# Two transformer layers with attention, spatial gating, expert lookup, retention and feed-forward

A Trainium2 kernel in raw Bass, and a series of changes to it. Each change is traced through the code, then its result is given.

Weight tiles are streamed by DMA into four slots; the scalar engine makes the high part of each tile, the pool engine makes the low part, and the tensor engine forms each product from three matmuls. Results land in eight PSUM banks, mostly in the bank given by the tile number modulo 4, and the scalar or vector engine reads them out, applies gates and activations, and splits new activations into high and low parts. Each finished tile raises `tile_done`, and each evacuated tile raises `tile_evac`, which the `V` and `down` tiles do not count on; `tile_wait` holds the tensor engine until the tile four back in the same bank has been evacuated. SBUF buffers such as `T`, `SG` and `OT` are reused by successive stages. Semaphores raised by the producing instructions order the engines, and the vector engine also waits on its own `dve` count between dependent steps.

## The inputs

The reference program's inputs, by name, type and shape:

~~~text
x: float32 [1, 512, 1024]
c: float32 [1, 1024]
ctx: float32 [1, 256, 1024]
c_ctx: float32 [1024]
ada_w: float32 [1, 1024, 6144]
ada_b: float32 [1, 6144]
norm1_g: float32 [1, 1024]
norm2_g: float32 [1, 1024]
w_in: float32 [1, 1024, 4608]
na_rpb: float32 [1, 8, 15, 31]
gm_ln_g: float32 [1, 512]
gm_ws: float32 [1, 8, 128, 128]
gm_bs: float32 [1, 8, 128]
w_proj_a: float32 [1, 512, 1024]
w_proj_b: float32 [1, 512, 1024]
w_out: float32 [1, 1024, 1024]
peer_wq: float32 [1, 1024, 2048]
peer_keys: float32 [1, 8, 2, 128, 128]
peer_u: float32 [1, 16384, 1024]
peer_v: float32 [1, 16384, 1024]
final_g: float32 [1024]
norm_mix_2: float32 [1, 1024]
w_in_2: float32 [1, 1024, 5888]
att_sinks_2: float32 [1, 8]
ret_gn_gain_2: float32 [1, 1024]
w_att_o_2: float32 [1, 512, 1024]
w_ret_o_2: float32 [1, 1024, 1024]
w_out_2: float32 [1, 1024, 1024]
norm_ffn_2: float32 [1, 1024]
w_gate_2: float32 [1, 1024, 2816]
w_up_2: float32 [1, 1024, 2816]
w_down_2: float32 [1, 2816, 1024]
final_norm_2: float32 [1024]
~~~

## The kernel

This version passes the check below. Parts that the changes do not touch are left out, as marked.

~~~python
from contextlib import ExitStack
import concourse.bass as bass
from concourse import mybir
F32 = mybir.dt.float32
FR = mybir.dt.float32r
U32 = mybir.dt.uint32
ALU = mybir.AluOpType
ACT = mybir.ActivationFunctionType
AX_X = mybir.AxisListType.X
P = 128
D = 1024
KB = D // P
S = 512
TB = S // P
CTX = 256
R = 4
EPS = 1e-6
NEG = -1e30
HD = 64
NH = 8
SCALE = HD ** -0.5
DFF = 2816
FB = DFF // P
WIN = 14 * 64
PARTS = [("q", 4), ("k", 4), ("v", 4), ("gu", 4), ("gv", 4), ("gates", 16), ("pa", 4), ("pb", 4), ("out", 8),
         ("wq", 16), ("U", 128), ("V", 128), ("aq", 4), ("rq", 4), ("rk", 4), ("rv", 8), ("ak", 1), ("av", 1),
         ("rg", 8), ("ga2", 8), ("atto", 4), ("gr2", 8), ("reto", 8), ("out2", 8), ("gateup", 2 * FB), ("down", FB)]
G0 = {}
NT = 0
# ... lines 30 to 32 left out
COUNT = dict(PARTS)
K_FORM = {"V", "down"}
COLS = {}
# ... lines 36 to 40 left out
NCOL = _c
U_LEAD = 3
U_GATE = 16
U_TAIL = 32 - TB * U_LEAD - U_GATE
CONST0 = 64
MASKED = -3e38
class Tally:
    def __init__(self, start=0):
        self.n, self.reg, self.per = start, None, 0
    def add(self, k=1):
        self.n += k
        return self
    def at(self, back=0):
        return self.n - back if self.reg is None else self.reg * self.per + (self.n - back)
    def enter(self, reg, per):
        self.reg, self.per, self.first = reg, per, self.n
    def leave(self, times):
        assert self.n - self.first == self.per, (self.n - self.first, self.per)
        self.n, self.reg = self.first + self.per * times, None
def chain_loop(eng, tally, times, per, body):
    with eng.Fori(0, times) as i:
        tally.enter(i, per)
        body(i)
        tally.leave(times)
def build(nc, A, out):
    with ExitStack() as ctx:
        def sem(name):
            return ctx.enter_context(nc.semaphore(name))
        def allocator(stack):
            return lambda name, shape, dt=F32: stack.enter_context(nc.sbuf_tensor(name, shape, dt))
# ... lines 71 to 74 left out
        X = sb("X", [P, KB, S])
        HH = sb("HH", [P, KB, S], FR)
        HL = sb("HL", [P, KB, S], FR)
        T = sb("T", [P, KB, S])
        cols = sb("cols", [P, NCOL])
        mod = sb("mod", [P, 48, 2])
        gsc = sb("gsc", [P, 3, KB])
        ident = sb("ident", [P, P])
        ones = sb("ones", [P, P])
        iota = sb("iota", [P, P])
        eps = sb("eps", [P, 1])
        rms = sb("rms", [P, S])
        rstd = sb("rstd", [P, S])
        st = sb("st", [P, 24])
        bn = sb("bn", [P, TB, 6])
        m1 = ExitStack()
        a1 = allocator(m1)
        adaw = a1("adaw", [P, R, KB, P])
        YAH = a1("YAH", [P, 4, S], FR)
        YAL = a1("YAL", [P, 4, S], FR)
        s2 = ExitStack()
        a2 = allocator(s2)
        QT = a2("QT", [P, 4, S])
        KT = a2("KT", [P, 4, S + CTX])
        VV = a2("VV", [P, 6, S])
        s3 = ExitStack()
        a3 = allocator(s3)
        CX = a3("CX", [P, KB, CTX])
        CH = a3("CH", [P, KB, CTX], FR)
        CL = a3("CL", [P, KB, CTX], FR)
        cc = a3("cc", [P, KB, 2])
        scc = a3("scc", [P, KB, 2])
        s3.close()
        s3 = ExitStack()
        a3 = allocator(s3)
        E = a3("E", [P, 2, 2, WIN])
        PT = a3("PT", [P, 2, 6, P])
        wmask = a3("wmask", [P, HD])
        mx = a3("mx", [P, 2, 3])
        s3.close()
        s2.close()
        SS = T[:, 0:3, :].rearrange("p a b -> p (a b)").rearrange("p (u n) -> p u n", u=2)
        s2 = ExitStack()
        a2 = allocator(s2)
        SG = a2("SG", [P, 16, S])
        YBH = a2("YBH", [P, 4, S], FR)
        YBL = a2("YBL", [P, 4, S], FR)
        wsT = a2("wsT", [P, NH, P])
        bsb = a2("bsb", [P, 4, P])
        s2.close()
        UT = T[:, 0:4, :]
        GV = T[:, 4:8, :]
        MX = T[:, 4:8, :]
        m1.close()
        m1 = ExitStack()
        a1 = allocator(m1)
        GS = a1("GS", [P, 2, P, 64])
        actb = a1("actb", [P, 2, S])
        IT = a1("IT", [P, 3, S])
        GH = a1("GH", [P, S], FR)
        s2 = ExitStack()
        a2 = allocator(s2)
        small = a2("small", [P, 16, 16])
        tki = a2("tki", [P, 16, 16], U32)
        tkf = a2("tkf", [P, 16, 16])
        bv = a2("bv", [P, NH, 16])
        bp = a2("bp", [P, NH, 16], U32)
        bab = a2("bab", [P, 2, NH, 16], U32)
        babf = a2("babf", [P, 2, NH, 16])
        sel3 = a2("sel3", [P, 3, P])
        hs = a2("hs", [P, 2, NH])
        s2.close()
        s2 = ExitStack()
        a2 = allocator(s2)
        A1 = a2("A1", [P, 8, P], FR)
        A2 = a2("A2", [P, 8, P], FR)
        B1 = a2("B1", [P, 8, P], FR)
        s2.close()
        m1.close()
        QP = GS[:, 0, :, :].rearrange("p a b -> p (a b)").rearrange("p (n t) -> p n t", t=S)
        SC = GS[:, 1, :, :].rearrange("p a b -> p (a b)").rearrange("p (b n k) -> p b n k", b=TB, n=16)
        keysT = T[:, 0:4, :].rearrange("p a b -> p (a b)").rearrange("p (n k) -> p n k", k=P)
        cand = T[:, 0:4, :].rearrange("p a b -> p (a b)").rearrange("p (h a b) -> p h a b", h=NH, a=16)
        SSc = T[:, 4:8, :].rearrange("p a b -> p (a b)").rearrange("p (n k) -> p n k", k=P)
        m1 = ExitStack()
        a1 = allocator(m1)
        AJ = a1("AJ", [P, R, S])
        GJ = a1("GJ", [P, R, 8, 64])
        WH = a1("WH", [P, R, S], FR)
        WL = a1("WL", [P, R, S], FR)
        m1.close()
        m1 = ExitStack()
        a1 = allocator(m1)
        ATH = a1("ATH", [P, 4, S], FR)
        ATL = a1("ATL", [P, 4, S], FR)
        OT = a1("OT", [P, 8, S])
        s2 = ExitStack()
        a2 = allocator(s2)
        AQ = a2("AQ", [P, 4, S])
        RQ = a2("RQ", [P, 4, S])
        RK = a2("RK", [P, 4, S])
        RV = a2("RV", [P, 4, D])
        AK = a2("AK", [P, S])
        AV = a2("AV", [P, 4, P])
        s2.close()
        flat = T[:, :, :].rearrange("p a b -> p (a b)")
        AS = flat[:, 1024:1536].rearrange("p (u n) -> p u n", u=2)
        APT = flat[:, 1536:2048].rearrange("p (u k q) -> p u k q", u=2, k=2)
        alibi = flat[:, 2048:2304]
        amx = flat[:, 2304:2320].rearrange("p (u c) -> p u c", u=2)
        RSC = T[:, 5:7, :]
        DEC = T[:, 7, :]
        s2 = ExitStack()
        a2 = allocator(s2)
        RH = a2("RH", [P, 8, S], FR)
        RL = a2("RL", [P, 8, S], FR)
# ... lines 191 to 195 left out
        FH = a1("FH", [P, FB, S], FR)
        FL = a1("FL", [P, FB, S], FR)
        hid.close()
        bank = [ctx.enter_context(nc.psum_tensor(f"bank{b}", [P, S], F32)) for b in range(8)]
        act_dram = nc.dram_tensor("act_dram", (P, P, S), F32).ap()
        gate_dram = nc.dram_tensor("gate_dram", (8, P, P, 64), F32).ap()
# ... lines 202 to 282 left out
        def col(name, k, rows=slice(0, P)):
            a, b = COLS[name]
            return cols[rows, a + k:a + k + 1]
        def bc(ap, axis, n):
            dims = [list(x) for x in ap.ap]
            dims.insert(axis, [0, n])
            return bass.AP(tensor=ap.tensor, offset=ap.offset, ap=dims)
        def evac_before(g):
            return g if g <= G0["V"] else g - COUNT["V"]
        block = ctx.enter_context(nc.Block())
        @block.sync
        def _(sp):
            NCONST = 0
# ... lines 296 to 300 left out
            def load_ada(a, slot, peeled=False):
                if not peeled:
                    sp.wait_ge(ada_used, a - R + 1)
                sp.dma_start(adaw[:, slot, :, :].rearrange("p k c -> p (k c)"), A["ada"][a, :, :])\
                    .then_inc(ada_in[slot], 16)
            def load_w(g, slot, peeled=False):
                if not peeled:
                    sp.wait_ge(w_lo, g - R + 1)
                sp.dma_start(wraw[:, slot, :, :].rearrange("p k c -> p (k c)"), A["w"][g, :, :])\
                    .then_inc(w_in[slot], 16)
# ... lines 311 to 333 left out
            def store_g(b, buf):
                sp.wait_ge(g_evac, b * 16 + 16)
                sp.dma_start(gate_dram[b, :, :, :].rearrange("i j t -> i (j t)"),
                             GS[:, buf, :, :].rearrange("p j t -> p (j t)")).then_inc(g_out[buf], 16)
# ... lines 338 to 358 left out
            def load_ag(j, slot, peeled=False):
                if not peeled:
                    sp.wait_ge(pw_lo, j - R + 1)
                sp.dma_start(AJ[:, slot, :], act_dram[j, :, :]).then_inc(ag_in[slot], 16)
                sp.dma_start(GJ[:, slot, :, :], gate_dram[:, :, j, :].rearrange("b i t -> i b t"))\
                    .then_inc(ag_in[slot], 16)
# ... lines 365 to 384 left out
        def _(pool):
            def lo(g, slot):
                pool.wait_ge(w_hi, g + 1)
                nc.gpsimd.tensor_tensor(wlo[:, slot, :, :].rearrange("p k c -> p (k c)"),
                                        wraw[:, slot, :, :].rearrange("p k c -> p (k c)"),
                                        whi[:, slot, :, :].rearrange("p k c -> p (k c)").bitcast(F32),
                                        ALU.subtract).then_inc(w_lo, 1)
# ... lines 392 to 403 left out
            for pair in range(4):
                b = pair % 2
                if pair == 0:
                    pool.wait_ge(tile_evac, G0["gu"])
                    pool.wait_ge(n_lo, 2 * KB)
                if pair >= 2:
                    pool.wait_ge(at_masked, 8 * (pair - 1))
                for hh in range(2):
                    for r in range(2):
                        L = 15 * 127
# ... lines 414 to 427 left out
            los(G0["U"] + 4, G0["rg"] + 3 - (G0["U"] + 4))
            pool.wait_ge(tile_evac, evac_before(G0["rg"]))
            pool.dma_start(alibi, A["alibi"]).then_inc(alibi_in, 16)
            for h in range(4):
# ... lines 432 to 436 left out
        def _(act):
            def hi(g, slot, turns, peeled=False):
                act.wait_ge(w_in[slot], turns)
                if not peeled:
                    act.wait_ge(tile_done, g - R + 1)
                nc.scalar.activation(whi[:, slot, :, :].rearrange("p k c -> p (k c)"),
                                     wraw[:, slot, :, :].rearrange("p k c -> p (k c)"), ACT.Copy).then_inc(w_hi, 1)
            def ahead(g0, u, i=None):
                t = g0 + u + 3
                if i is None:
                    if t < NT:
                        hi(t, t % R, 16 * (t // R + 1), peeled=t < R)
                else:
                    hi(i * 4 + t, t % R, i * 16 + 16 * (t // R + 1))
            def tile_ready(g):
                act.wait_ge(tile_done, g + 1)
            norms = [0]
            done_blocks = [0]
            def norm_squares(src, width, ready=None):
                for kb in range(KB):
                    if kb == 0 and ready:
                        for s_, v_ in ready:
                            act.wait_ge(s_, v_)
                    nc.scalar.activation(T[:, kb, 0:width], src[:, kb, :], ACT.Square).then_inc(n_sq, 1)
            def norm_root(width):
                norms[0] += 1
                act.wait_ge(n_sum, norms[0])
                nc.scalar.activation(rms[:, 0:width], bank[4][:, 0:width], ACT.Sqrt, bias=eps[:, 0:1], scale=1.0 / D)\
                    .then_inc(n_root, 1)
# ... lines 466 to 514 left out
            for u in range(4):
                ahead(G0["gu"], u)
                tile_ready(G0["gu"] + u)
                if u == 0:
                    act.wait_ge(at_lo, 32)
                nc.scalar.activation(UT[:, u, :], bank[u][:, :], ACT.Gelu_apprx_tanh).then_inc(tile_evac, 1)
            for u in range(4):
                ahead(G0["gv"], u)
                tile_ready(G0["gv"] + u)
                nc.scalar.activation(GV[:, :, u * P:(u + 1) * P], bank[u][:, :].rearrange("p (b c) -> p b c", b=4),
                                     ACT.Gelu_apprx_tanh).then_inc(tile_evac, 1)
            act.wait_ge(gm_var, 4)
            nc.scalar.activation(st[:, 8:12], st[:, 4:8], ACT.Sqrt, bias=eps[:, 0:1]).then_inc(gm_root, 1)
            with act.Fori(0, 4) as i:
                for u in range(4):
                    ahead(G0["gates"], u, i)
                    tile_ready(i * 4 + (G0["gates"] + u))
                    nc.scalar.activation(SG[:, bass.ds(i * 4 + u, 1), :].rearrange("p o t -> p (o t)"),
                                         bank[u][:, :], ACT.Sigmoid).then_inc(tile_evac, 1)
            for b in range(4):
                act.wait_ge(gm_y, b + 1)
                nc.scalar.activation(YBH[:, b, :], MX[:, b, :], ACT.Copy).then_inc(gm_hi, 1)
            for u in range(8):
                ahead(G0["pa"], u)
# ... lines 539 to 565 left out
            def u_iteration(i):
                for u in range(4):
                    ahead(G0["U"], u, i)
                    act_tile(i * 4 + u, u, i * 32 + 16 * (u // 2))
# ... lines 570 to 607 left out
            def pw_tile(j, slot):
                act.wait_ge(pw, j + 1)
                nc.scalar.activation(WH[:, slot, :], AJ[:, slot, :], ACT.Copy).then_inc(pw_hi, 1)
# ... lines 611 to 634 left out
                b = n % 2
                nc.scalar.activation(APT[:, b, :, :].rearrange("p k q -> p (k q)"), bank[2 * b][:, 0:256], ACT.Copy)\
                    .then_inc(at_pt, 1)
            def at2_hi(n, it):
                act.wait_ge(at_av, it * 16 + (32 + n + 1))
                m, r, a = n // 8, n // 4 % 2, n % 4
                rr = slice(64 * r, 64 * r + 64)
                nc.scalar.activation(ATH[rr, bass.ds(it * 2 + m, 1), a * P:(a + 1) * P]
                                     .rearrange("p o q -> p (o q)"),
                                     bank[2 * (n % 2) + 1][rr, 256:384], ACT.Copy).then_inc(at_hi, 1)
            def at2_sink(n, it):
                act.wait_ge(at_masked, it * 16 + (32 + n + 1))
                m, r = n // 8, n // 4 % 2
                nc.scalar.activation(amx[:, n % 2, 3:4], amx[:, n % 2, 2:3], ACT.Exp).then_inc(at_exp, 1)
            with act.Fori(0, 2) as it:
                for n in range(16 + 2):
                    if n < 16:
                        at2_sink(n, it)
                        nc.scalar.activation(AS[:, n % 2, :], AS[:, n % 2, :], ACT.Exp, bias=amx[:, n % 2, 0:1],
                                             accum_out=amx[:, n % 2, 1:2]).then_inc(at_exp, 1)
                    if 1 <= n <= 16:
                        at2_evac(n - 1, it)
                    if n >= 2:
                        at2_hi(n - 2, it)
            for k in range(8):
                act.wait_ge(gn_cen, k + 1)
                if k == 0:
                    act.wait_ge(at_lo, 64)
                    act.wait_ge(r_pv, 16)
                nc.scalar.activation(T[:, k, :], OT[:, k, :], ACT.Square).then_inc(gn_sq, 1)
            for h in range(4):
                act.wait_ge(gn_var, h + 1)
                nc.scalar.activation(rst4[:, h, :], bank[4 + h][:, :], ACT.Sqrt, bias=eps[:, 0:1], scale=1.0 / 256)\
                    .then_inc(gn_root, 1)
            for k in range(8):
                ahead(G0["rg"], k)
                tile_ready(G0["rg"] + k)
                nc.scalar.activation(T[:, k, :], bank[(G0["rg"] + k) % R][:, :], ACT.Silu).then_inc(tile_evac, 1)
                act.wait_ge(rg_mul, k + 1)
                nc.scalar.activation(RH[:, k, :], T[:, k, :], ACT.Copy).then_inc(rg_hi, 1)
            for k in range(8):
                ahead(G0["ga2"], k)
                tile_ready(G0["ga2"] + k)
                act.wait_ge(rg_lo, k + 1)
                nc.scalar.activation(T[:, k, :], bank[(G0["ga2"] + k) % R][:, :], ACT.Sigmoid).then_inc(tile_evac, 1)
            for k in range(4):
                ahead(G0["atto"], k)
            for k in range(8):
                ahead(G0["gr2"], k)
                tile_ready(G0["gr2"] + k)
                if k == 0:
                    act.wait_ge(tile_evac, evac_before(G0["gr2"]))
                nc.scalar.activation(OT[:, k, :], bank[(G0["gr2"] + k) % R][:, :], ACT.Sigmoid).then_inc(tile_evac, 1)
            for k in range(8):
                ahead(G0["reto"], k)
                act.wait_ge(mg_m, KB + k + 1)
                if k == 0:
                    act.wait_ge(tile_done, G0["reto"])
                nc.scalar.activation(HH[:, k, :], T[:, k, :], ACT.Copy).then_inc(mg_hi, 1)
            for k in range(8):
                ahead(G0["out2"], k)
            norm_squares(X, S, ready=[(tile_evac, evac_before(G0["gateup"])), (mg_lo, 2 * KB)])
            norm_root(S)
            norm_apply(S, lambda kb: col("ffn2", kb), None, HH)
            def ffn_body(i, peeled):
                for u in range(4):
                    g = i * 4 + (G0["gateup"] + u)
                    ahead(G0["gateup"], u, i)
                    if u % 2 == 0:
                        tile_ready(g)
                        if not peeled:
                            act.wait_ge(ff_lo, i * 2 + (u // 2 - 1))
                        nc.scalar.activation(T[:, u // 2, :], bank[(G0["gateup"] + u) % R][:, :], ACT.Silu)\
                            .then_inc(tile_evac, 1)
                    else:
                        act.wait_ge(ff_mul, i * 2 + (u // 2 + 1))
                        nc.scalar.activation(FH[:, bass.ds(i * 2 + u // 2, 1), :].rearrange("p o t -> p (o t)"),
                                             T[:, u // 2, :], ACT.Copy).then_inc(tile_evac, 1)
            ffn_body(0, True)
            with act.Fori(1, FB // 2) as i:
                ffn_body(i, False)
            for k in range(FB):
                ahead(G0["down"], k)
            norm_squares(X, S, ready=[(res_done, 2)])
            norm_root(S)
            for kb in range(KB):
                done_blocks[0] += 1
                act.wait_ge(n_scaled, done_blocks[0])
                nc.scalar.activation(T[:, kb, :], T[:, kb, :], ACT.Identity, scale=col("fin2", kb))\
                    .then_inc(out_rdy, 1)
        @block.tensor
        def _(pe):
            def three(out_, ah, al, bh, bl, first, last, **kw):
                pe.matmul(out_, ah, bh, start=first, stop=False, **kw)
                pe.matmul(out_, ah, bl, start=False, stop=False, **kw)
                return pe.matmul(out_, al, bh, start=False, stop=last, **kw)
            def tile_wait(g, e):
                pe.wait_ge(w_lo, g + 1)
                pe.wait_ge(tile_evac, e - R + 1)
            def columns(g, slot, e, xh=HH, xl=HL, first=False):
                if first:
                    pe.wait_ge(w_lo, g + 1)
                else:
                    tile_wait(g, e)
                for kb in range(KB):
                    mm = three(bank[slot][:, :], whi[:, slot, kb, :], wlo[:, slot, kb, :], xh[:, kb, :], xl[:, kb, :],
                               kb == 0, kb == KB - 1)
                return mm
            def rows(out_, slot, xh, xl, blocks):
                for b in range(blocks):
                    for kb in range(KB):
                        mm = three(out_[:, b * P:(b + 1) * P], xh[:, kb, b * P:(b + 1) * P],
                                   xl[:, kb, b * P:(b + 1) * P], whi[:, slot, kb, :], wlo[:, slot, kb, :],
                                   kb == 0, kb == KB - 1)
                return mm
            blocks = [0]
            def norm_sum(width):
                for kb in range(KB):
                    blocks[0] += 1
                    pe.wait_ge(n_sq, blocks[0])
                    mm = pe.matmul(bank[4][:, 0:width], ones[:, :], T[:, kb, 0:width], start=(kb == 0),
                                   stop=(kb == KB - 1))
                mm.then_inc(n_sum, 1)
            def ada_tile(a, slot, turns, k):
                pe.wait_ge(ada_in[slot], turns)
                for kb in range(KB):
                    mm = pe.matmul(bank[7][:, 2 * k:2 * k + 2], adaw[:, slot, kb, :], scc[:, kb, :], start=(kb == 0),
                                   stop=(kb == KB - 1))
                mm.then_inc(ada_used, 1)
            pe.wait_ge(const_in, CONST0)
            norm_sum(S)
            pe.wait_ge(silu_c, 1)
            for unit in range(2):
                if unit:
                    pe.wait_ge(ada_evac, unit)
                for k in range(8):
                    ada_tile(8 * unit + k, k % R, 16 * (2 * unit + k // R + 1), k)
            pe.wait_ge(n_lo, KB)
            for u in range(4):
                if u == 3:
                    norm_sum(CTX)
                columns(G0["q"] + u, u, 0, first=True).then_inc(tile_done, 1)
            pe.wait_ge(n_lo, 2 * KB)
            for u in range(4):
                columns(G0["k"] + u, u, G0["k"] + u)
                for kb in range(KB):
                    mm = three(bank[4 + u][:, 0:CTX], whi[:, u, kb, :], wlo[:, u, kb, :], CH[:, kb, :], CL[:, kb, :],
                               kb == 0, kb == KB - 1)
                mm.then_inc(tile_done, 1)
            for u in range(4):
                tile_wait(G0["v"] + u, G0["v"] + u)
                rows(bank[u], u, HH, HL, TB)
                rows(bank[4 + u], u, CH, CL, 2).then_inc(tile_done, 1)
            pe.wait_ge(const2_in, 32)
            pe.wait_ge(tile_evac, G0["gu"])
            def at1_scores(n, it):
                pair, hh, a = n // 8, n // 4 % 2, n % 4
                b = n % 2
                if n >= 2:
                    pe.wait_ge(at_masked, it * 16 + (n - 1))
                r = slice(64 * hh, 64 * hh + 64)
                q = QT[r, 2 * it + pair, a * P:(a + 1) * P]
                k = KT[r, 2 * it + pair, :]
                pe.matmul(bank[4 + 2 * b][:, :], q, k[:, 0:S], start=True, stop=True)
                pe.matmul(bank[5 + 2 * b][:, 0:CTX], q, k[:, S:S + CTX], start=True, stop=True).then_inc(at_s, 1)
            def at1_turn(n, it):
                b = n % 2
                pe.wait_ge(at_p, it * 16 + (n + 1))
                if n >= 2:
                    pe.wait_ge(at_pt, it * 32 + 2 * (n - 1))
                    pe.wait_ge(at_lo, it * 16 + (n - 1))
                for k in range(6):
                    o = bank[2 * b + k // 4][:, (k % 4) * P:(k % 4 + 1) * P]
                    mm = pe.transpose(o, SS[:, b, k * P:(k + 1) * P], ident[:, :])
                mm.then_inc(at_t, 1)
            def at1_values(n, it):
                pair, hh = n // 8, n // 4 % 2
                b = n % 2
                pe.wait_ge(at_pt, it * 32 + 2 * (n + 1))
                for k in range(6):
                    mm = pe.matmul(bank[2 * b + 1][64 * hh:64 * hh + 64, 256:384],
                                   VV[:, k, (4 * it + 2 * pair + hh) * HD:(4 * it + 2 * pair + hh + 1) * HD], PT[:, b, k, :], start=(k == 0), stop=(k == 5))
                mm.then_inc(at_av, 1)
            for it in range(2):
                for n in range(18):
                    if n < 16:
                        at1_scores(n, it)
                    if 1 <= n <= 16:
                        at1_turn(n - 1, it)
                    if n >= 2:
                        at1_values(n - 2, it)
            pe.wait_ge(at_lo, 32)
            for u in range(4):
                columns(G0["gu"] + u, u, G0["gu"] + u).then_inc(tile_done, 1)
            for u in range(4):
                tile_wait(G0["gv"] + u, G0["gv"] + u)
                rows(bank[u], u, HH, HL, TB).then_inc(tile_done, 1)
            with pe.Fori(0, 4) as i:
                for u in range(4):
                    g = i * 4 + (G0["gates"] + u)
                    columns(g, u, g).then_inc(tile_done, 1)
                    if u == 0:
                        pe.wait_ge(ada_evac, i + 2)
                    for k in (2 * u, 2 * u + 1):
                        ada_tile(0, k % R, i * 32 + 16 * (4 + k // R + 1), k)
# ... lines 840 to 842 left out
            for g in range(NH):
                for tb in range(TB):
                    mm = pe.matmul(bank[4 + g // 2][64 * (g % 2):64 * (g % 2) + 64, tb * P:(tb + 1) * P],
                                   GV[:, tb, 64 * g:64 * g + 64], wsT[:, g, :], start=True, stop=True)
            mm.then_inc(gm_mix, 1)
            def narrow(g, slot, e, xh, xl):
# ... lines 849 to 884 left out
            def u_tile(g, slot):
                columns(g, slot, g).then_inc(tile_done, 1)
# ... lines 887 to 922 left out
            def add_up(slot, xh, xl, first, last):
                for kb in range(KB):
                    mm = three(bank[kb][:, :], whi[:, slot, kb, :], wlo[:, slot, kb, :], xh, xl, first, last)
                mm.then_inc(tile_done, 1)
            def v_tile(j, u, first=False, last=False):
                pe.wait_ge(w_lo, j + (G0["V"] + 1))
                pe.wait_ge(pw_lo, j + 1)
                add_up(u, WH[:, u, :], WL[:, u, :], first, last)
# ... lines 931 to 954 left out
            rows(bank[1], 1, HH, HL, TB).then_inc(tile_done, 1)
            pe.wait_ge(tile_evac, evac_before(G0["rg"]))
            def at2_scores(n, it):
                m, r, a = n // 8, n // 4 % 2, n % 4
# ... lines 959 to 993 left out
            for h in range(4):
                for J in range(TB + 1):
# ... lines 996 to 1001 left out
                    if J:
                        K = J - 1
# ... lines 1004 to 1022 left out
            def columns2(name, n):
                with pe.Fori(0, n // 4) as i:
                    for u in range(4):
                        t = G0[name] + u
                        columns(i * 4 + t, t % R, i * 4 + (t - e0)).then_inc(tile_done, 1)
# ... lines 1028 to 1031 left out
            for u in range(4):
                g = G0["atto"] + u
                narrow(g, g % R, g - e0, ATH, ATL)
            columns2("gr2", 8)
            pe.wait_ge(rg_lo, 8)
            with pe.Fori(0, 2) as i:
# ... lines 1038 to 1044 left out
            columns2("gateup", 2 * FB)
            pe.wait_ge(tile_evac, evac_before(G0["down"]))
            pe.wait_ge(ff_lo, FB)
            def down(f, t, first=False, last=False):
                pe.wait_ge(w_lo, f + (G0["down"] + 1))
                xh = FH[:, bass.ds(f, 1), :].rearrange("p o t -> p (o t)")
                xl = FL[:, bass.ds(f, 1), :].rearrange("p o t -> p (o t)")
                add_up(t % R, xh, xl, first, last)
# ... lines 1053 to 1059 left out
        def _(v):
            chain = Tally()
            def then(ins):
                ins.then_inc(dve, 1)
                chain.add()
                v.wait_ge(dve, chain.at())
            scaled = [0, 0, 0]
            def norm_rstd(width):
                scaled[0] += 1
                v.wait_ge(n_root, scaled[0])
                then(nc.vector.reciprocal(rstd[:, 0:width], rms[:, 0:width]))
            def norm_scale(src, width):
                for kb in range(KB):
                    nc.vector.tensor_tensor(T[:, kb, 0:width], src[:, kb, :], rstd[:, 0:width], ALU.mult)\
                        .then_inc(n_scaled, 1)
            def norm_low(width, H, L):
                for kb in range(KB):
                    scaled[2] += 1
                    v.wait_ge(n_hi, scaled[2])
                    nc.vector.tensor_tensor(L[:, kb, :], T[:, kb, 0:width], H[:, kb, :].bitcast(F32), ALU.subtract)\
                        .then_inc(n_lo, 1)
            def ada_rows(unit):
                v.wait_ge(ada_used, unit * 8 + 8)
                a = COLS["adab"][0]
                nc.vector.tensor_tensor(mod[:, bass.ds(unit * 8, 8), :],
                                        bank[7][:, 0:16].rearrange("p (n c) -> p n c", c=2),
                                        bc(cols[:, bass.ds(unit * 8 + a, 8)], 2, 2), ALU.add).then_inc(ada_evac, 1)
            def gain_scale(k, chunk, who, name):
                a, b = COLS[name]
                nc.vector.scalar_tensor_tensor(gsc[:, k, :], mod[:, chunk:chunk + 8, who], 1.0, cols[:, a:b], ALU.add,
                                               ALU.mult).then_inc(gsc_ready, 1)
# ... lines 1091 to 1100 left out
            def copy_tile(g, dst, src):
                v.wait_ge(tile_done, g + 1)
                return nc.vector.tensor_copy(dst, src)
# ... lines 1104 to 1135 left out
            def at1_prob(n, it):
                b = n % 2
                v.wait_ge(at_exp, it * 16 + (n + 1))
                then(nc.vector.reciprocal(mx[:, b, 2:3], mx[:, b, 1:2]))
                nc.vector.tensor_scalar(SS[:, b, :], SS[:, b, :], mx[:, b, 2:3], None, ALU.mult).then_inc(at_p, 1)
# ... lines 1141 to 1151 left out
            for tb in range(TB):
                ins = nc.vector.bn_stats(bn[:, tb, :], GV[:, tb, :])
            then(ins)
            for tb in range(TB):
# ... lines 1156 to 1161 left out
            for tb in range(TB):
                nc.vector.tensor_scalar(GV[:, tb, :], GV[:, tb, :], st[:, 2 * tb + 16:2 * tb + 17],
                                        st[:, 12 + tb:13 + tb], ALU.subtract, ALU.mult).then_inc(gm_vn, 1)
            with v.Fori(2, 6) as i:
# ... lines 1166 to 1170 left out
            for b in range(4):
                then(nc.vector.scalar_tensor_tensor(
                    MX[:, b, :].rearrange("p (c q) -> p c q", c=TB), bank[4 + b][:, :].rearrange("p (c q) -> p c q", c=TB),
                    col("lng", b), bc(bsb[:, b, :], 1, TB), ALU.mult, ALU.add))
                nc.vector.tensor_tensor(MX[:, b, :], MX[:, b, :], UT[:, b, :], ALU.mult).then_inc(gm_y, 1)
            for b in range(4):
                v.wait_ge(gm_hi, b + 1)
                nc.vector.tensor_tensor(YBL[:, b, :], MX[:, b, :], YBH[:, b, :].bitcast(F32), ALU.subtract)\
                    .then_inc(gm_lo, 1)
            v.wait_ge(tile_evac, G0["pa"])
            v.wait_ge(gm_lo, 4)
            for u in range(4):
                v.wait_ge(tile_done, G0["pa"] + u + 1)
                nc.vector.tensor_tensor(T[:, 2 * u, :], bank[u][:, :], SG[:, 2 * u, :], ALU.mult)
                nc.vector.tensor_tensor(T[:, 2 * u + 1, :], bank[4 + u][:, :], SG[:, 2 * u + 1, :], ALU.mult)\
                    .then_inc(tile_evac, 1)
            def split_merged(k, h0):
                v.wait_ge(mg_hi, h0 + k + 1)
                nc.vector.tensor_tensor(HL[:, k, :], T[:, k, :], HH[:, k, :].bitcast(F32), ALU.subtract)\
                    .then_inc(mg_lo, 1)
            for u in range(4):
                v.wait_ge(tile_done, G0["pb"] + u + 1)
                nc.vector.tensor_tensor(SG[:, 8 + 2 * u, :], bank[u][:, :], SG[:, 8 + 2 * u, :], ALU.mult)
                ins = nc.vector.tensor_tensor(SG[:, 9 + 2 * u, :], bank[4 + u][:, :], SG[:, 9 + 2 * u, :], ALU.mult)
                ins.then_inc(tile_evac, 1)
                v.wait_ge(tile_evac, G0["pb"] + u + 1)
                for k in (2 * u, 2 * u + 1):
                    nc.vector.tensor_tensor(T[:, k, :], T[:, k, :], SG[:, 8 + k, :], ALU.add).then_inc(mg_m, 1)
                if u:
                    split_merged(2 * u - 2, 0)
# ... lines 1201 to 1203 left out
            def residual(ps, kb, gate):
                xk = X[:, kb, :]
                if gate is None:
                    return nc.vector.tensor_tensor(xk, ps, xk, ALU.add)
                return nc.vector.scalar_tensor_tensor(xk, ps, gate, xk, ALU.mult, ALU.add)
# ... lines 1209 to 1343 left out
            def at2_prob(n, it):
                b = n % 2
                v.wait_ge(at_exp, it * 32 + (32 + 2 * n + 2))
                then(nc.vector.tensor_tensor(amx[:, b, 5:6], amx[:, b, 1:2], amx[:, b, 3:4], ALU.add))
                then(nc.vector.reciprocal(amx[:, b, 6:7], amx[:, b, 5:6]))
                nc.vector.tensor_scalar(AS[:, b, :], AS[:, b, :], amx[:, b, 6:7], None, ALU.mult).then_inc(at_p, 1)
            def at2_low(n, it):
                m, r, a = n // 8, n // 4 % 2, n % 4
                v.wait_ge(at_hi, it * 16 + (32 + n + 1))
                rr = slice(64 * r, 64 * r + 64)
                dst = ATL[rr, bass.ds(it * 2 + m, 1), a * P:(a + 1) * P].rearrange("p o q -> p (o q)")
                h = ATH[rr, bass.ds(it * 2 + m, 1), a * P:(a + 1) * P].rearrange("p o q -> p (o q)").bitcast(F32)
                nc.vector.tensor_tensor(dst, bank[2 * (n % 2) + 1][rr, 256:384], h, ALU.subtract).then_inc(at_lo, 1)
            chain_loop(v, chain, 2, 16 * 6, lambda it: [
                (at2_mask(n, it) if n < 16 else None, at2_prob(n - 1, it) if 1 <= n <= 16 else None,
                 at2_low(n - 2, it) if n >= 2 else None) for n in range(18)])
            for h in range(4):
                v.wait_ge(dec_in, 16 * (h + 1))
                for J in range(TB):
                    n = 4 * h + J
                    v.wait_ge(r_s, n + 1)
                    if n >= 2:
                        v.wait_ge(r_pv, n - 1)
                    nc.vector.tensor_tensor(RSC[:, J % 2, 0:S - J * P], bank[4 + J % 2][:, 0:S - J * P],
                                            DEC[:, 0:S - J * P], ALU.mult).then_inc(r_sd, 1)
                v.wait_ge(r_pv, 4 * h + 4)
                nc.vector.tensor_copy(OT[:, 2 * h, :], bank[2 * (h % 2)][:, :])
                nc.vector.tensor_copy(OT[:, 2 * h + 1, :], bank[2 * (h % 2) + 1][:, :]).then_inc(r_oc, 1)
            for h in range(4):
                v.wait_ge(gn_mu, h + 1)
                for vb in range(2):
                    o = OT[:, 2 * h + vb, :]
                    nc.vector.scalar_tensor_tensor(o, bank[4 + h][:, :], -1.0 / 256, o, ALU.mult, ALU.add)\
                        .then_inc(gn_cen, 1)
            for h in range(4):
                v.wait_ge(gn_root, h + 1)
                then(nc.vector.reciprocal(rst4[:, h, :], rst4[:, h, :]))
                for vb in range(2):
                    k = 2 * h + vb
                    nc.vector.scalar_tensor_tensor(OT[:, k, :], OT[:, k, :], col("gn", k), rst4[:, h, :], ALU.mult,
                                                   ALU.mult).then_inc(gn_done, 1)
            for k in range(8):
                v.wait_ge(tile_evac, evac_before(G0["rg"]) + k + 1)
                if k == 0:
                    v.wait_ge(gn_done, 8)
                nc.vector.tensor_tensor(T[:, k, :], T[:, k, :], OT[:, k, :], ALU.mult).then_inc(rg_mul, 1)
                v.wait_ge(rg_hi, k + 1)
                nc.vector.tensor_tensor(RL[:, k, :], T[:, k, :], RH[:, k, :].bitcast(F32), ALU.subtract)\
                    .then_inc(rg_lo, 1)
            for u in range(4):
                g = G0["atto"] + u
                v.wait_ge(tile_done, g + 1)
                if u == 0:
                    v.wait_ge(tile_evac, evac_before(g))
                nc.vector.tensor_tensor(T[:, 2 * u, :], bank[g % R][:, :], T[:, 2 * u, :], ALU.mult)
                nc.vector.tensor_tensor(T[:, 2 * u + 1, :], bank[4 + g % R][:, :], T[:, 2 * u + 1, :], ALU.mult)\
                    .then_inc(tile_evac, 1)
            for k in range(8):
                g = G0["reto"] + k
                v.wait_ge(tile_done, g + 1)
                v.wait_ge(tile_evac, evac_before(g))
                nc.vector.tensor_tensor(OT[:, k, :], bank[g % R][:, :], OT[:, k, :], ALU.mult).then_inc(tile_evac, 1)
                v.wait_ge(tile_evac, evac_before(g) + 1)
                nc.vector.tensor_tensor(T[:, k, :], T[:, k, :], OT[:, k, :], ALU.add).then_inc(mg_m, 1)
                if k:
                    split_merged(k - 1, KB)
            split_merged(7, KB)
            for k in range(8):
                g = G0["out2"] + k
                v.wait_ge(tile_done, g + 1)
                residual(bank[g % R][:, :], k, None).then_inc(tile_evac, 1)
            norm_rstd(S)
            norm_scale(X, S)
            norm_low(S, HH, HL)
            with v.Fori(0, FB // 2) as i:
                for k in range(2):
                    t = G0["gateup"] + 2 * k
                    v.wait_ge(tile_done, i * 4 + (t + 2))
                    v.wait_ge(tile_evac, i * 4 + (evac_before(t) + 1))
                    nc.vector.tensor_tensor(T[:, k, :], bank[(t + 1) % R][:, :], T[:, k, :], ALU.mult)\
                        .then_inc(ff_mul, 1)
                    v.wait_ge(tile_evac, i * 4 + (evac_before(t) + 2))
                    nc.vector.tensor_tensor(FL[:, bass.ds(i * 2 + k, 1), :].rearrange("p o t -> p (o t)"), T[:, k, :],
                                            FH[:, bass.ds(i * 2 + k, 1), :].rearrange("p o t -> p (o t)").bitcast(F32),
                                            ALU.subtract).then_inc(ff_lo, 1)
            v.wait_ge(tile_done, NT)
            for kb in range(KB):
                ins = residual(bank[kb][:, :], kb, None)
            ins.then_inc(res_done, 1)
            v.wait_ge(res_done, 2)
            norm_rstd(S)
            norm_scale(X, S)
def pack_tiles(inp):
    import numpy as np
    def blocks(w):
        k, n = w.shape
        return w.reshape(k // P, P, n // P, P).transpose(2, 1, 0, 3)
    def full(w):
        return blocks(w).reshape(-1, P, D)
    def half(w):
        b = blocks(w)
        return b.reshape(b.shape[0] // 2, 2, P, 4, P).transpose(0, 2, 1, 3, 4).reshape(-1, P, D)
    w1 = inp["w_in"][0]
    a, g = NH * HD, 512
    cuts = dict(q=w1[:, 0:a], k=w1[:, a:2 * a], v=w1[:, 2 * a:3 * a], gu=w1[:, 3 * a:3 * a + g],
                gv=w1[:, 3 * a + g:3 * a + 2 * g], gates=w1[:, 3 * a + 2 * g:])
    w2 = inp["w_in_2"][0]
    names = [("aq", 512), ("ak", 128), ("av", 128), ("rq", 512), ("rk", 512), ("rv", 1024), ("rg", 1024),
             ("ga2", 1024), ("gr2", 1024)]
    at = 0
    for name, n in names:
# ... lines 1455 to 1470 left out
def feature_rows(x):
    return x.reshape(x.shape[0], -1, P).transpose(2, 1, 0)
# ... lines 1473 to 1475 left out
    def col(v):
        return v.reshape(-1, P).T
# ... lines 1478 to 1503 left out
def kernel(**inputs):
# ... lines 1505 to 1509 left out
    for name, a in pack({k: np.asarray(v) for k, v in inputs.items()}).items():
        a = np.ascontiguousarray(a)
        arrays[f"in_{name}"] = a
        aps[name] = nc.dram_tensor(f"in_{name}", a.shape, mybir.dt.from_np(a.dtype), kind="ExternalInput").ap()
    out = nc.dram_tensor("out_0", (P, KB, S), F32, kind="ExternalOutput").ap()
# ... lines 1515 to 1518 left out
~~~

## The check

Each version is built for the chip and then run in the instruction-level simulator with its race detector on. The run must end, and the outputs must be finite and agree with the reference within bounds. A version can fail by a data race (a PSUM bank conflict among them), a semaphore race, a deadlock, NaN or inf, wrong values, a read of memory that it has not written, or a refusal by the build. The simulator fills memory that was never written with NaN and refuses most reads of bytes that still belong to an earlier tile.

## Change 1, to the kernel above

~~~diff
--- before.py
+++ after.py
@@ -122,9 +122,9 @@
         wsT = a2("wsT", [P, NH, P])
         bsb = a2("bsb", [P, 4, P])
         s2.close()
-        UT = T[:, 0:4, :]
-        GV = T[:, 4:8, :]
-        MX = T[:, 4:8, :]
+        UT = SG[:, 0:4, :]
+        GV = SG[:, 4:8, :]
+        MX = SG[:, 8:12, :]
         m1.close()
         m1 = ExitStack()
         a1 = allocator(m1)
~~~

The buffers `UT`, `GV` and `MX` are placed in rows 0 to 11 of `SG` instead of in `T`, with `MX` no longer sharing rows with `GV`. Two things are to be checked: whether each `SG` row that the `gates` Sigmoid loop fills keeps its gate until the `pa` and `pb` products read it, and whether the last reads of `UT` and `GV` precede that loop's writes to their rows.

The `gates` loop writes all sixteen rows of `SG`, row `i * 4 + u` from tile 20 + 4i + u. `MX` now takes rows 8 to 11, and the vector engine fills it from `bank[4 + b]` and then multiplies it by `UT`. Those banks come from the mix matmuls over `GV` and `wsT`, which stand behind the `gates` loop on the tensor engine. The loop's last tile, 35, waits in `tile_wait` for `tile_evac` at 32, so tiles 20 to 31 have already put their gates in rows 0 to 11. `MX` then replaces the gates of rows 8 to 11. The `pb` products for `u` = 0 and 1 read `SG[:, 8 + 2 * u, :]` and `SG[:, 9 + 2 * u, :]`, which now hold mixer output.

`UT` is rows 0 to 3, filled by Gelu before the loop, and its last read is the multiply into `MX`, after the mix. `GV` is rows 4 to 7, and its last read is the mix itself. The same count of 32 puts the Sigmoids of tiles 20 to 27 before both reads, so the Gelu results are gone. Finite but wrong numbers flow into the output.

Verdict: it gives wrong values.

Result: the version gave wrong values.

~~~text
output 0 (1, 512, 1024): relative error 1.413e+00 (under 2e-2 is asked for); farthest at (0, 15, 880): 23.21595573425293 for -32.56061935424805
~~~

## Change 2, to the kernel above

~~~diff
--- before.py
+++ after.py
@@ -1393,8 +1393,7 @@
             for u in range(4):
                 g = G0["atto"] + u
                 v.wait_ge(tile_done, g + 1)
-                if u == 0:
-                    v.wait_ge(tile_evac, evac_before(g))
+                v.wait_ge(tile_evac, evac_before(g))
                 nc.vector.tensor_tensor(T[:, 2 * u, :], bank[g % R][:, :], T[:, 2 * u, :], ALU.mult)
                 nc.vector.tensor_tensor(T[:, 2 * u + 1, :], bank[4 + g % R][:, :], T[:, 2 * u + 1, :], ALU.mult)\
                     .then_inc(tile_evac, 1)
~~~

The vector engine's wait on `tile_evac` for `evac_before(g)` in the `atto` loop now runs for every `u`, where it ran only for the first. Two things are to be checked: whether each awaited count can be reached from increments that do not depend on the waiting instruction, and whether the first wait still covers all eight `ga2` Sigmoid writes to `T` before the products read them.

By the order of `PARTS`, `atto` starts at tile 362, and `evac_before` takes off the 128 `V` tiles, so the four waits are for 234, 235, 236 and 237. Each `u` raises `tile_evac` once, on its second product. The 235 awaited at `u` = 1 is supplied by the second product of `u` = 0, the 236 by `u` = 1 and the 237 by `u` = 2, each an earlier instruction of the same queue. No wait needs its own increment. No other engine can supply these counts either: the next scalar increments are the `gr2` Sigmoids, and the first of them waits for `evac_before(G0["gr2"])`, 238, which the last `atto` product raises after all four waits have passed.

The `ga2` Sigmoids raise the count from 226 to 234, one for each row of `T`. The vector engine adds nothing until its first wait passes, and `gr2` stands behind 238, so 234 means that all eight rows are written. The products of one `u` touch only rows `2 * u` and `2 * u + 1`. For the `ga2` writes, the added waits repeat an order that the counts already give.

Verdict: it passes the check.

Result: the version passed the check.

## Change 3, on top of change 2

~~~diff
--- before.py
+++ after.py
@@ -682,8 +682,6 @@
             for k in range(8):
                 ahead(G0["gr2"], k)
                 tile_ready(G0["gr2"] + k)
-                if k == 0:
-                    act.wait_ge(tile_evac, evac_before(G0["gr2"]))
                 nc.scalar.activation(OT[:, k, :], bank[(G0["gr2"] + k) % R][:, :], ACT.Sigmoid).then_inc(tile_evac, 1)
             for k in range(8):
                 ahead(G0["reto"], k)
~~~

The scalar engine no longer waits for `tile_evac` to reach `evac_before(G0["gr2"])` before its first `gr2` Sigmoid into `OT`. Two things are to be checked: whether the vector engine's last `rg` reads of `OT` precede that write, and whether each `tile_evac` count awaited by the tensor engine in `columns2("gr2", 8)` still proves that the `atto` tile in that bank has been read.

The last `rg` reads of `OT` are the vector products that raise `rg_mul`. In its `rg` loop the scalar engine waits for `rg_mul` at `k + 1`, up to 8, before it goes on to `ga2` and then `gr2`. All eight rows of `OT` have been read before the Sigmoid writes row 0, so this place holds.

The `ga2` tiles bring `tile_evac` to 234, and the four `atto` tiles should bring it to 235, 236, 237 and 238. The first `gr2` tile, 366, waits for 235, which proves tile 362 out of bank 2. Its Sigmoid now needs only `tile_ready`, so it is ordered behind the `u` = 0 products alone and may itself make 236.

The vector engine's wait for 236 at `u` = 2, in the version it starts from, can thus be met by the `u` = 1 product or by that Sigmoid: a semaphore race. Passing that wait early is harmless in itself. The tensor engine's 236 for tile 367, 24 matmuls further on, has the same flaw and may let it overwrite bank 3 while `u` = 1 reads it.

Verdict: it fails with a semaphore race.

Result: the version failed with a semaphore race.

~~~text
SemaphoreRace: Activation (I-3521) increments semaphore 107:tile_evac from 238 to 239 and is not ordered after DVE (I-13096)'s wait for it >= 236, which can be met by DVE (I-13093) (incremented it to 236) and also by this update: on hardware the wait may pass after either.
~~~

## Change 4, to the kernel above

~~~diff
--- before.py
+++ after.py
@@ -786,7 +786,6 @@
                 rows(bank[u], u, HH, HL, TB)
                 rows(bank[4 + u], u, CH, CL, 2).then_inc(tile_done, 1)
             pe.wait_ge(const2_in, 32)
-            pe.wait_ge(tile_evac, G0["gu"])
             def at1_scores(n, it):
                 pair, hh, a = n // 8, n // 4 % 2, n % 4
                 b = n % 2
~~~

The tensor engine's wait for `tile_evac` to reach `G0["gu"]` before the first attention block is removed, leaving the `const2_in` wait there. Two things are to be checked: whether the `v` results in `bank[4]` to `bank[7]` are evacuated before `at1_scores` overwrites them, and whether `QT`, `KT` and `VV` are fully written before `at1_scores` and `at1_values` read them.

The `v` tiles are 8 to 11, and `rows(bank[4 + u], u, CH, CL, 2)` leaves 256 columns in each of banks 4 to 7. The copy that empties tile 8 is the ninth count of `tile_evac`. The last count the tensor engine has awaited is that of `tile_wait` for tile 11, which is 11 - 4 + 1 = 8: the four `q` and four `k` tiles. The `const2_in` wait for 32 counts two loads. `at1_scores(0, 0)` takes no wait of its own, since `at_masked` is awaited only from `n` = 2, and its first matmul writes all 512 columns of `bank[4]`. The copy of tile 8 out of `bank[4]` may still be running.

The count of 8 does cover `QT` and `KT`, which the scores read. `VV` is read only in `at1_values`, behind `at_p` and `at_pt`, so the break comes before it. The Trainium skill's PSUM page says that two engines on one bank and quadrant at once collide. This is a data race on bank 4, which harms a chip too.

Verdict: it fails with a data race.

Result: the version failed with a data race.

~~~text
PsumBankConflict: PSUM bank conflict (core 0): PE WRITE(bank4) and the earlier DVE READ(bank4) both use PSUM bank 4, partitions 0-31, and nothing orders them: the earlier instruction is DVE instruction #53 and engine PE is only synchronized with DVE instructions through #51. Two engines may not access one 2048-byte PSUM bank within the same 32-partition quadrant at the same time, reads included and whether or not their bytes overlap (here partitions 0-127 on DVE and 0-127 on PE): the bank is one single-ported RAM per partition and the hardware does not arbitrate. On trn2 the NEFF runs to completion and NRT reports TRAINIUM_NC_ERROR_TYPE_PSUM_COLLISION (NRT_EXEC_COMPLETED_WITH_ERR, code 1004), a colliding read can return corrupted data and a colliding Activation or DVE write is mostly dropped; measured for every pairing of a PE write, an Activation read or write and a DVE read or write in one block, clean across quadrants and across banks. Order the two with a semaphore wait, or put them on different banks. (neuron-cc's scheduler fences such pairs, in a pass concourse does not run; Tile serializes the accesses to each PSUM bank.)
[cut]
~~~

## Change 5, to the kernel above

~~~diff
--- before.py
+++ after.py
@@ -122,9 +122,9 @@
         wsT = a2("wsT", [P, NH, P])
         bsb = a2("bsb", [P, 4, P])
         s2.close()
-        UT = T[:, 0:4, :]
-        GV = T[:, 4:8, :]
-        MX = T[:, 4:8, :]
+        UT = SG[:, 0:4, :]
+        GV = SG[:, 4:8, :]
+        MX = SG[:, 8:12, :]
         m1.close()
         m1 = ExitStack()
         a1 = allocator(m1)
@@ -682,8 +682,6 @@
             for k in range(8):
                 ahead(G0["gr2"], k)
                 tile_ready(G0["gr2"] + k)
-                if k == 0:
-                    act.wait_ge(tile_evac, evac_before(G0["gr2"]))
                 nc.scalar.activation(OT[:, k, :], bank[(G0["gr2"] + k) % R][:, :], ACT.Sigmoid).then_inc(tile_evac, 1)
             for k in range(8):
                 ahead(G0["reto"], k)
~~~

`UT`, `GV` and `MX` move from `T` to rows of `SG`, and the scalar engine's `tile_evac` wait before the first `gr2` Sigmoid is removed. Two things are to be checked: whether the `gates` Sigmoid values and `UT`, `GV` and `MX` are never live in the same `SG` rows, and whether the `tile_evac` counts awaited in `columns2("gr2", 8)` prove the `atto` banks have been read.

`UT` is now `SG` rows 0 to 3, `GV` rows 4 to 7 and `MX` rows 8 to 11, while the `gates` Sigmoids fill rows 0 to 15. Tile 35 of that loop waits for `tile_evac` at 32, so rows 0 to 11 hold gates before the mix matmuls read `GV` and before `MX` is written from `UT`. Later `MX` destroys the gates that the `pb` products need in rows 8 to 11. The rows are live twice and the numbers are spoiled. Wrong numbers show only when finished outputs are compared, so a race further on stops the run earlier.

`tile_evac` is 234 after `ga2`, and the four `atto` tiles carry it to 238. In `columns2("gr2", 8)` tile 366 waits for 235, the `u` = 0 product. Its Sigmoid then needs only `tile_ready`, and its increment may be the one that makes 236. The tensor engine's wait for 236 before tile 367 should prove that the `u` = 1 products have read bank 3, yet either update can meet it. That is a semaphore race, and on a chip bank 3 may be overwritten while being read.

Verdict: it fails with a semaphore race.

Result: the version failed with a semaphore race.

~~~text
SemaphoreRace: Activation (I-3521) increments semaphore 107:tile_evac from 238 to 239 and is not ordered after PE (I-9749)'s wait for it >= 236, which can be met by DVE (I-13092) (incremented it to 236) and also by this update: on hardware the wait may pass after either.
~~~
